# A change to a kernel

A Trainium2 kernel in raw Bass. Each change is traced through the code before it is run; then its result is given, and at the end why.

## The inputs

From the reference program:

~~~python
D_MODEL = 1024
BATCH = 1
SEQ = 256
DEPTH = 1
ATT_HEADS = 8
ATT_KV_HEADS = 2
ATT_HEAD_DIM = 64
ATT_GROUP = ATT_HEADS // ATT_KV_HEADS
WINDOW = 128
BLOCK = 128
ML_HEADS = 4
ML_HEAD_DIM = 128
ML_CHUNK = 64
CONV_WIDTH = 4
MEM_LEN = 256
X_HEADS = 4
X_HEAD_DIM = 128
N_GROUPS = 4
EXPERTS_PER_GROUP = 8
N_EXPERTS = N_GROUPS * EXPERTS_PER_GROUP
TOP_K = 2
D_EXPERT = 512
MOE_BLOCK = 128
EPS = 1e-6
ATT_Q = ATT_HEADS * ATT_HEAD_DIM
ATT_KV = ATT_KV_HEADS * ATT_HEAD_DIM
ML_W = ML_HEADS * ML_HEAD_DIM
MIX_WIDTH = ATT_Q + ML_W
IN_SPLITS = [ATT_Q, ATT_KV, ATT_KV, 2 * ML_W, ML_W, ML_W, 2 * ML_HEADS]
IN_COLS = sum(IN_SPLITS)
IN_OFFSETS = [int(v) for v in np.cumsum(IN_SPLITS)[:-1]]
DEPTH_2 = 2
N_MIXERS = 4
D_FF = 2816
REL_BUCKETS = 32
REL_MAX_DIST = 2048
REL_HEADS = 8
A_HEADS = 8
A_HEAD_DIM = D_MODEL // A_HEADS
IDX_HEADS = 8
IDX_DIM = 64
TOPK_MAX = 256
Q_BLOCK = 128
A_IN = 3 * D_MODEL + IDX_HEADS * IDX_DIM + IDX_DIM + IDX_HEADS
B_CHUNK = 128
B_GROUPS = 8
def setup_inputs(seed=0):
    out = dict(first_inputs(seed))
    for name, value in second_inputs(seed + 1).items():
        if name != "x":
            out[name + "_2"] = value
    return out
def setup_inputs(seed=0):
    import zlib
    import numpy as np
    out = dict(_drawn_inputs(seed))
    spreads = {}
    factors = {'norm_cross': 8.0,
     'norm_mem': 4.162,
     'b_router_group': 16.131,
     'b_router_expert': 4.452,
     'b_b_in_2': 4.06,
     'b_ln_g_2': 3.416,
     'b_ln_b_2': 8.0,
     'norm_ffn': 3.106,
     'b_b_sp_2': 3.334}
    for name, (base, spread) in spreads.items():
        noise = np.random.default_rng([zlib.crc32(name.encode()), seed]).standard_normal(out[name].shape)
        drawn = base * np.exp(spread * noise) if base else spread * noise
        out[name] = __import__('jax').numpy.asarray(drawn.astype(out[name].dtype))
    for name, factor in factors.items():
        out[name] = (out[name] * factor).astype(out[name].dtype)
    return out
~~~

## The kernel

This version passes the check below. Parts that the changes do not touch are left out, as marked.

~~~python
import itertools
import numpy as np
import concourse.bass as bass
from concourse import mybir
from contextlib import ExitStack
F32 = mybir.dt.float32
F32R = mybir.dt.float32r
I32 = mybir.dt.int32
ALU = mybir.AluOpType
ACT = mybir.ActivationFunctionType
AX = mybir.AxisListType
# ... lines 12 to 26 stand in the diff
T = range(2)
def head_at(n):
    return 2 * (n % 4) + n // 4
def shape_constants():
# ... lines 31 to 33 left out
    def put(name, a):
        o, n = CONST_AT[name]
        c[:, o:o + n] = a.reshape(128, n)
# ... lines 37 to 42 left out
    put("causal", np.stack([np.where(s <= p + 128 * t, 0.0, NEG) for t in range(2)], 1))
    put("iota", np.broadcast_to(np.arange(32), (128, 32)))
    put("places", np.broadcast_to(np.arange(256), (128, 256)))
    put("before", np.broadcast_to(np.arange(32) - 64, (128, 32)))
# ... lines 47 to 53 stand in the diff
        d = 255 - j
        b = d if d < 16 else min(31, 16 + int(np.log(d / 16.0) / np.log(128.0) * 16))
# ... lines 56 to 60 left out
    def up(self, name):
        assert name not in self.now, name
        self.n += self.step
        self.now[name] = self.n
        return self.sem, self.step
    def at(self, name):
        assert not self.known or name in self.known, name
        return self.sem, self.known.get(name, self.step)
# ... lines 69 to 72 left out
def weight_parts():
# ... lines 74 to 77 left out
    def pair(name, at, c0, u0, n):
# ... lines 79 to 83 left out
    def ffn(name, i, j):
# ... lines 85 to 110 left out
    def both(kind, j, blocks):
# ... lines 112 to 114 left out
    rows, columns = ((0, 0), (512, 0)), ((0, 0), (0, 512))
# ... lines 116 to 151 left out
    buffer, left, after, extra = {}, {}, {}, {}
# ... lines 153 to 159 left out
        after[j] = None
# ... lines 161 to 174 left out
    at, oldest = {}, list(OPEN)
# ... lines 176 to 180 left out
    return at, sorted(RINGS, key=lambda p: (oldest.index(RINGS[p]), p))
# ... lines 182 to 186 left out
class Kernel:
    def __init__(self, nc, ctx, a, out, counts):
        self.nc, self.a, self.out = nc, a, out
        self.base = -(-nc.sbuf_base // 32) * 32
        self.signals, self.counts = {}, counts
# ... lines 192 to 194 left out
        self.first, self.memory, self.cross, self.moe, self.f0, self.A, self.f1, self.f2, self.B, self.f3, self.end = [
            Stage(make, n) for n in STAGES]
        self.rest = Stage(make, "rest")
        self.w_hi, self.w_lo, self.w_used = make("w_hi"), make("w_lo"), make("w_used")
        self.d = {n: make("d_" + n, 16) for n in LANDINGS}
        self.parts, self.at = weight_parts()
        first, f0 = self.at["moe"], self.at["f0"]
        place, ring = expert_places(first, f0 - first)
# ... lines 203 to 205 left out
        self.before_it, last = {}, {}
# ... lines 207 to 215 left out
        self.buffer, self.left, self.after, self.extra = split_plan(split, self.at["a_out"])
        for x in range(SPLIT):
            self.left[f0 + x] = max(i for i in self.expert if place[i] in SPLITS)
        at = self.place
        self.cst = at("cst", 0, KEPT_W)
        self.gcol = at("gcol", 1832, 128)
        self.rows = at("rows", 1960, 128)
        self.X = at("X", 2088, 2, 1024)
        self.xtmp = at("xtmp", 4136, 2, 512)
        self.small = at("small", 5160, 512)
        self.ring = at("ring", 5672, RING, PART)
        self.XT = (at("XTh", 15912, 8, 256, dtype=F32R), at("XTl", 17960, 8, 256, dtype=F32R))
        self.wh = at("wh", 20008, SPLIT, PART, dtype=F32R)
        self.wl = at("wl", 26152, SPLIT, PART, dtype=F32R)
# ... lines 230 to 232 left out
        self.toep = nc.dram_tensor("toep", (8, 128, 512), F32, kind="Internal").ap()
# ... lines 234 to 240 stand in the diff
        self.tiny_at = 0
        tiny = self.tiny
        self.sink, self.bgate, self.brout = tiny(8), tiny(8), tiny(36)
        self.rtab, self.mhalf, self.ss, self.rstd = tiny(8), tiny(8), tiny(2), tiny(2)
        self.mx, self.dn, self.esk, self.lf, self.gi, self.ga = [tiny(16) for _ in range(6)]
        self.M, self.em, self.sq = tiny(8), tiny(8), tiny(8)
# ... lines 247 to 253 stand in the diff
        here = self.here
        self.MT = (here("MTh", 0, 8, 256, dtype=F32R), here("MTl", 2048, 8, 256, dtype=F32R))
        self.mem, self.memg = here("mem", 4096, 2, 1024), here("memg", 6144, 2, 1024)
        self.xs1, self.gmix = here("xs1", 8192, 2, 1024), here("gmix", 10240, 1024)
# ... lines 258 to 276 left out
        self.warm = here("warm", 20512, 128)
# ... lines 278 to 282 left out
        self.PT = [here(f"PT{x}", 256 * x, 256, dtype=F32R) for x in T]
        self.sg, self.hr_ = here("sg", 512, 512), here("hrows", 1024, 512)
        self.hT_ = here("hTs", 1536, 4, 128)
        self.sqm = here("sqm", 2048, 1024)
        self.gffn = here("gffn", 3072, 1024)
        self.y = (here("yh", 2048, 1024, dtype=F32R), here("yl", 3072, 1024, dtype=F32R))
        self.gfin = here("gfin", 13344, 1024)
        self.Z, self.none = at("Z", 4648, 4, 32), at("none", 4912, 64)
        self.rt, self.both = here("rt", 6080, 2, 36), at("both", 4848, 2, 32, dtype=F32R)
        self.lists2 = at("ints2", 4976, 64, dtype=I32)
        self.six2, self.gix2 = self.lists2[:, 0:32], self.lists2[:, 32:64]
        self.wr, self.wrg_flat = here("wr", 20512, 8, 36), at("wrg", 4648, 384)
        self.wrg = self.wrg_flat[:, 0:288].rearrange("p (k n) -> p k n", n=36)
        self.xgT = (here("xgT0", 4096, 8, 128), here("xgT1", 5120, 8, 128))
        self.Rk, self.H = at("Rk", 4136, 4, 128, dtype=F32R), at("H", 4648, 2, 128)
        self.rest_Rk, self.H0 = here("rest_Rk", 5120, 4, 128, dtype=F32R), here("H0", 5632, 2, 128)
        self.odp, self.odg = here("odp", 5888, 4, 16, dtype=F32R), here("odg", 5952, 4, 32)
        self.o12p = here("o12p", 20512, 4, 16)
        self.wk = here("wk", 20512, 4, 2, 32)
        self.ints, self.tok = here("ints", 20776, 72, dtype=I32), here("tok", 20848, 16)
# ... lines 303 to 309 stand in the diff
        self.yy = [here(f"yy{x}", 1024 * x, 1024) for x in range(4)]
# ... lines 311 to 336 left out
    def place(self, name, o, *dims, dtype=F32):
# ... lines 338 to 340 left out
    def here(self, name, o, *dims, dtype=F32):
        return self.place(name, A0 + o, *dims, dtype=dtype)
    def const(self, name):
        o, n = CONST_AT[name]
        return self.cst[:, o:o + n]
    def tiny(self, n):
        o, self.tiny_at = self.tiny_at, self.tiny_at + n
        assert self.tiny_at <= 512
        return self.small[:, o:o + n]
    def bank(self, b, n=512, o=0):
        return self.PS[:, b * 512 + o:b * 512 + o + n]
    def gate_bank(self, m, h, c, t):
        return 4 + 2 * t + c % 2 if m is self.f0 else 4 - h + 2 * (c % 2) + t
    def col(self, name, k=0, n=1):
        o = GAIN[name] + k
        return self.gcol[:, o:o + n]
# ... lines 357 to 369 left out
    def pieces(self, i):
        n, b = self.parts[i][0] * self.parts[i][1], self.buffer[i]
        both = (self.wh[:, b, :], self.wl[:, b, :]) if b < SPLIT else self.more_a
        return [x[:, 0:n] for x in both]
    def weights(self, i):
        return [x.rearrange("p (k n) -> p k n", n=self.parts[i][1]) for x in self.pieces(i)]
def wide(x, n, m):
    return x.unsqueeze(2).broadcast_to([128, n, m])
def opened(k, place, h):
    m, c, co = k.first, k.cross, k.at["co"]
    return {"ua": ((k.w_lo.at(co - 2),), (k.w_lo.at(co - 1),)), "ub": ((m.s.at("hq1"),), (c.pe.at("xt1.1"), c.s.at("sq1"))),
            "uc": ((c.pe.at("qt1"),), (m.pe.at("ht1"), m.v.at("kc3"))), "ud": ((c.pe.at("sc1.1"),), (c.pe.at("pt1"),)),
# ... lines 382 to 388 stand in the diff
    for place, h in some:
        i = k.at["moe"] + OPEN.index(place)
        for ready in opened(k, place, h):
            sp.wait_ge(*ready)
# ... lines 393 to 443 left out
def rows_of(pe, o, xt, kx, t, w, kw, c0, c1, first, final):
    return three(pe, o, [x[:, kx, 128 * t:128 * t + 128] for x in xt], [x[:, kw, c0:c1] for x in w], first, final)
# ... lines 446 to 448 left out
def add_rows(v, k, m, name, t, nn, b, scale=None):
    xv = k.X[:, t, 512 * nn:512 * nn + 512]
    if scale is None:
        v.tensor_tensor(xv, k.bank(b), xv, ALU.add).then_inc(*m.v.up(name))
    else:
        v.scalar_tensor_tensor(xv, k.bank(b), scale, xv, ALU.mult, ALU.add).then_inc(*m.v.up(name))
def entry_bank(h, t, nn):
    return h + 2 * t + nn if isinstance(h, int) else h[2 * t + nn]
def enter_half(pe, k, m, t, nn, h, xg=None):
# ... lines 458 to 461 left out
        mm = pe.transpose(k.bank(entry_bank(h, t, nn), 128, 128 * j), src[:, t, o:o + 128], k.ident)
    mm.then_inc(*m.pe.up(f"xt{t}.{nn}"))
def enter_tensor(pe, k, m, t, h, xg=None):
    for nn in T:
        enter_half(pe, k, m, t, nn, h, xg)
def enter_gain(v, k, m, t, nn, ready, landed=None, gain=None, xg=None, x=None):
    if (t, nn) == (0, 0):
        v.wait_ge(*(k.d["gain"].at(m.name) if landed is None else landed))
    v.wait_ge(*ready)
# ... lines 471 to 473 left out
def enter_high(s, k, m, t, h, xt=None, halves=T):
    for nn in halves:
        s.wait_ge(*m.pe.at(f"xt{t}.{nn}"))
        s.activation((k.XT if xt is None else xt)[0][:, 4 * nn:4 * nn + 4, 128 * t:128 * t + 128],
                     k.bank(entry_bank(h, t, nn)).rearrange("p (k i) -> p k i", k=4), ACT.Copy).then_inc(
            *m.s.up(f"xh{t}.{nn}"))
def enter_scalar(s, k, m, t, h, ready, xg=None):
    enter_high(s, k, m, t, h)
# ... lines 482 to 498 stand in the diff
                 accum_out=k.ss[:, t:t + 1]).then_inc(*m.s.up(f"sq{t}"))
def enter_low(v, k, m, t, h, xt=None, halves=T):
    for nn in halves:
        hi, lo = [x[:, 4 * nn:4 * nn + 4, 128 * t:128 * t + 128] for x in (k.XT if xt is None else xt)]
        v.wait_ge(*m.s.at(f"xh{t}.{nn}"))
        v.tensor_tensor(lo, k.bank(entry_bank(h, t, nn)).rearrange("p (k i) -> p k i", k=4), hi.bitcast(F32),
                        ALU.subtract).then_inc(*m.v.up(f"xl{t}.{nn}"))
# ... lines 506 to 508 left out
def enter_mean(v, k, m, t, ss=None, rstd=None):
    ss, rstd = (k.ss, k.rstd) if ss is None else (ss, rstd)
    v.wait_ge(*m.s.at(f"sq{t}"))
    v.tensor_scalar(rstd[:, t:t + 1], ss[:, t:t + 1], 1.0 / 1024, 1e-6, ALU.mult, ALU.add).then_inc(
        *m.v.up(f"ms{t}"))
def enter_gpsimd(g, k, m, rstd=None):
    rstd = k.rstd if rstd is None else rstd
# ... lines 516 to 524 left out
        for kk in range(k0, k1):
# ... lines 526 to 539 left out
def deep_tail(pe, k, m, i, xt, nk, h, nxt):
    p0 = nk // 2 - 3
    for t in T:
        for p in range(p0, p0 + 3):
# ... lines 544 to 546 left out
            for nn in T:
                for j in range(2):
                    kk = 2 * p + j
# ... lines 550 to 557 left out
def tail_vector(v, k, m, i, h, nxt, scale=None):
    for t in T:
        for nn in T:
# ... lines 561 to 592 left out
def rows_part(pe, k, i, xt, p, nparts, jobs):
    pe.wait_ge(*k.w_lo.at(i))
    w = k.weights(i)
    for b, t, c0, c1 in jobs:
        for j in range(4):
            kk = 4 * p + j
# ... lines 599 to 624 left out
def warm(pe, k, left, right, b, n):
    for _ in range(n):
        pe.matmul(k.bank(b, 128), lhsT=left, rhs=right, start=True, stop=True)
def first_tensor(pe, k):
    m, PS, bank, XT, MT, M = k.first, k.PS, k.bank, k.XT, k.MT, k.memory
# ... lines 630 to 636 left out
        for kk in range(k0, k1):
# ... lines 638 to 661 left out
        mm = pe.matmul(bank(3, 128, 128 * t), lhsT=k.ones, rhs=k.diag[:, t, :], start=True, stop=True)
# ... lines 663 to 677 left out
        mm = pe.transpose(bank(3, 8, 256 + 8 * t), k.gT[0:8, 128 * t:128 * t + 128], k.ident[0:8, 0:8])
# ... lines 679 to 712 left out
        mm = pe.matmul(bank(7, 128, 128 * t), lhsT=k.ones, rhs=k.diagm[:, t, :], start=True, stop=True)
# ... lines 714 to 733 left out
        mm = pe.matmul(PS[0:4, 3584:3840], lhsT=nlf[:, j, :], rhs=k.upper[:, j, :], start=False, stop=j == 1)
# ... lines 735 to 742 left out
        mm = pe.matmul(PS[:, 2048 + 256 * h:2304 + 256 * h], lhsT=k.sel[:, 128 * h:128 * h + 128], rhs=k.crow,
                       start=True, stop=True)
# ... lines 745 to 757 left out
        mm = pe.matmul(PS[:, 256 * h:256 * h + 256], lhsT=k.cv[:, h, 128:256], rhs=k.cv[:, 4 + h, :], start=True,
                       stop=True)
# ... lines 760 to 771 left out
    em, st = m.v.at("em1"), m.s.at("sT0")
# ... lines 773 to 822 left out
    def query(p, t):
# ... lines 824 to 827 left out
        for j in range(4):
            kk = 4 * p + j
# ... lines 830 to 876 left out
# ... lines 877 to 903 stand in the diff
    v.memset(k.warm, 0.0).then_inc(*m.v.up("warm"))
    v.memset(k.mhalf, -0.5)
    def scaled(t):
        for nn in T:
# ... lines 908 to 931 left out
        for nn in T:
# ... lines 933 to 1024 left out
    m4, e4, d4 = [[x[:, 4 * t:4 * t + 4] for t in T] for x in (k.M, k.em, k.dn)]
# ... lines 1026 to 1163 left out
    v.memset(k.wrg_flat[:, 288:384], 0.0)
# ... lines 1165 to 1176 stand in the diff
    s.dma_start(k.rows[0:8, :], a["conv_b"][0].rearrange("(k p) -> k p", p=128)).then_inc(*k.d["rows"].up("convb"))
# ... lines 1178 to 1207 left out
    s.activation(ga3, ga3, ACT.Exp, scale=-1.0).then_inc(*m.s.up("gexp"))
# ... lines 1209 to 1212 left out
    def exps(t):
# ... lines 1214 to 1216 left out
        for h in range(8):
            o = 8 * t + h
            ex = s.activation(k.L[t][:, h, :], k.L[t][:, h, :], ACT.Exp, bias=k.mx[:, o:o + 1],
                              accum_out=k.dn[:, o:o + 1])
# ... lines 1221 to 1236 left out
    for t in T:
        s.wait_ge(*m.v.at(f"att{t}"))
        s.activation(k.junk1[:, 512 * t:512 * t + 512], k.att[:, t, :], ACT.Square,
                     accum_out=k.ssa[:, t:t + 1]).then_inc(*m.s.up(f"asq{t}"))
# ... lines 1241 to 1248 left out
    for t in T:
        e4 = k.em[:, 4 * t:4 * t + 4]
# ... lines 1251 to 1254 left out
        s.activation(e4, e4, ACT.Exp, scale=-1.0).then_inc(*m.s.up(f"em{t}"))
# ... lines 1256 to 1269 left out
    for t in T:
        s.wait_ge(*m.v.at(f"hv{t}"))
        for h in range(4):
            o = 512 * t + 128 * h
            sq = s.activation(k.junk2[:, o:o + 128], k.hm[:, t, 128 * h:128 * h + 128], ACT.Square,
                              accum_out=k.sq[:, 4 * t + h:4 * t + h + 1])
# ... lines 1276 to 1297 left out
    for t in T:
        for h in range(4):
# ... lines 1300 to 1302 left out
            s.activation(k.Lc[:, t, h, :], PS[:, o:o + 256], ACT.Exp, bias=k.mx[:, 4 * t + h:4 * t + h + 1],
                         scale=k.r128[:, t:t + 1], accum_out=k.dn[:, 8 + 4 * t + h:9 + 4 * t + h]).then_inc(
                *c.s.up(f"ex{t}.{h}"))
    def high(t):
        s.wait_ge(*c.pe.at(f"o{t}"))
        s.activation(XT[0][:, 0:4, 128 * t:128 * t + 128], bank(t).rearrange("p (h s) -> p h s", h=4),
                     ACT.Copy).then_inc(*c.s.up(f"oh{t}"))
    high(0)
    s.wait_ge(*c.pe.at("pt1"))
    s.activation(k.pcT[:, 1].rearrange("p a b -> p (a b)"), PS[:, 3072:4096], ACT.Copy).then_inc(*c.s.up("pT1"))
    high(1)
# ... lines 1314 to 1319 stand in the diff
    g.dma_start(k.hot, a["hot"][0:32]).then_inc(*k.d["rel"].up("hot"))
# ... lines 1321 to 1330 left out
    g.dma_start(k.attg, a["norm_att_out"].broadcast_to([128, 512])).then_inc(*k.d["ga"].up("ga"))
# ... lines 1332 to 1353 left out
def first_sync(sp, k):
# ... lines 1355 to 1361 left out
    sp.dma_start(k.X[:, 1, :], a["x"][0, 128:256, :]).then_inc(*k.d["x1"].up(1))
    load_part(sp, k, 2)
    ones = CONST_AT["iota"][0]
    sp.dma_start(k.cst[:, ones:KEPT_W], a["cst"][:, ones:KEPT_W]).then_inc(*k.d["ones"].up("ones"))
    load_part(sp, k, 3)
    sp.dma_start(k.gmem, a["norm_mem"].broadcast_to([128, 1024])).then_inc(*k.d["gmem"].up("gmem"))
    sp.dma_start(k.mem, a["mem"][0].rearrange("(t p) n -> p t n", p=128)).then_inc(*k.d["mem"].up("mem"))
    load_part(sp, k, 4)
    sp.dma_start(k.cst[:, 128:ones], a["cst"][:, 128:ones]).then_inc(*k.d["cst"].up("cst"))
    for i in range(5, k.at["moe"]):
# ... lines 1372 to 1413 stand in the diff
        for x in range(4):
            o = 128 * (4 * q + x)
            for t in T:
                mm = pe.matmul(k.bank(2 + q, 128, 128 * x), lhsT=k.X[:, t, o:o + 128], rhs=H[:, t, :], start=t == 0,
                               stop=t == 1)
        mm.then_inc(*m.pe.up(f"xt{j}.{q}g"))
# ... lines 1420 to 1424 left out
        mm = pe.matmul(k.bank(2, 16), lhsT=k.Rk[:, q, :], rhs=k.odp[:, q, :], start=q == 0, stop=q == 3)
# ... lines 1426 to 1429 left out
        mm = pe.matmul(k.bank(3, 32), lhsT=k.Rk[:, q, :].bitcast(F32), rhs=k.odg[:, q, :], start=q == 0, stop=q == 3)
# ... lines 1431 to 1435 left out
        mm = pe.matmul(out, lhsT=k.rest_Rk[:, q, :], rhs=od[:, q], start=q == 0, stop=q == 3)
    mm.then_inc(*m.pe.up(p + "slots"))
def experts_tensor(pe, k):
    m, bank = k.moe, k.bank
# ... lines 1440 to 1464 left out
    def combine(j, nn):
        for x, ready in ((0, m.s.at(f"yh{j}.{nn}")), (1, m.v.at(f"yl{j}.{nn}"))):
            pe.wait_ge(*ready)
# ... lines 1468 to 1471 left out
                    mm.then_inc(*m.pe.up(f"c{t}.{nn}"))
# ... lines 1473 to 1486 stand in the diff
            pe.wait_ge(*m.s.at(f"hc{j - 1}"))
# ... lines 1488 to 1503 left out
        for kk in range(k0, k1):
# ... lines 1505 to 1537 left out
    pe.wait_ge(*k.w_lo.at(i + 1))
# ... lines 1539 to 1541 left out
    rows(1, 4, 8).then_inc(*k.w_used.up(i + 1))
# ... lines 1543 to 1620 stand in the diff
        *m.v.up(p + "Rk"))
def slots_lists(v, k, m, lists, p=""):
    v.wait_ge(*m.pe.at(p + "slots"))
    n = lists.shape[1]
    v.tensor_scalar(k.none[:, 0:n], k.bank(2, n), 0.0, float(NONE), ALU.is_equal, ALU.mult).then_inc(*m.v.up(p + "none"))
    v.wait_ge(*m.v.at(p + "none"))
    v.scalar_tensor_tensor(lists, k.bank(2, n), -1.0, k.none[:, 0:n], ALU.add, ALU.add).then_inc(*m.v.up(p + "lists"))
def seats_first(s, k, j):
    s.wait_ge(*k.moe.pe.at(f"xt{j}.0g"))
# ... lines 1630 to 1635 stand in the diff
                    wide(k.col("ffn", 4, 4), 4, 128), ALU.mult).then_inc(*k.moe.v.up(f"xc{j}.1g"))
def tokens_out(v, k, j):
    m = k.moe
    if j > 1:
        v.wait_ge(*m.pe.at(f"xt{j - 1}.1g"))
    for t in T:
        v.tensor_scalar(k.H[:, t, :], k.Rk[:, t, :].bitcast(F32), k.o12p[:, t, j:j + 1], None, ALU.mult).then_inc(
            *m.v.up(f"Ha{j}.{t}"))
    for t in T:
        v.wait_ge(*m.v.at(f"Ha{j}.{t}"))
        v.scalar_tensor_tensor(k.H[:, t, :], k.Rk[:, 2 + t, :].bitcast(F32), k.o12p[:, 2 + t, j:j + 1], k.H[:, t, :],
                               ALU.mult, ALU.add).then_inc(*m.v.up(f"H{j}.{t}"))
def experts_vector(v, k):
    m, bank = k.moe, k.bank
# ... lines 1650 to 1707 left out
def gates_vector(v, k):
    m = k.moe
    g1, e1, g2 = k.st[:, 0:2], k.st[:, 2:4], k.st[:, 4:6]
# ... lines 1711 to 1713 left out
    v.reciprocal(g2, g2).then_inc(*m.v.up("gr"))
    v.wait_ge(*m.s.at("ed"))
    v.tensor_scalar(g1, e1, 1.0, None, ALU.add).then_inc(*m.v.up("ga"))
    v.wait_ge(*m.v.at("ga"))
    v.reciprocal(g1, g1).then_inc(*m.v.up("gb"))
    v.wait_ge(*m.v.at("gb"))
    v.tensor_tensor(g1, g1, g2, ALU.mult).then_inc(*m.v.up("gc"))
    v.wait_ge(*m.v.at("gc"))
    v.tensor_tensor(e1, e1, g1, ALU.mult).then_inc(*m.v.up("gd"))
def moe_scalar(s, k):
# ... lines 1724 to 1737 stand in the diff
    def high(j, nn):
# ... lines 1739 to 1741 left out
        s.activation(k.y[0][:, 512 * nn:512 * nn + 512], bank(2 + nn), ACT.Copy,
                     scale=k.gseat[:, j:j + 1]).then_inc(*m.s.up(f"yh{j}.{nn}"))
    def turned(j):
# ... lines 1745 to 1747 left out
        s.activation(k.hT_.rearrange("p k i -> p (k i)"), bank(1), ACT.Copy).then_inc(*m.s.up(f"hc{j}"))
# ... lines 1749 to 1754 left out
        s.activation(k.sg, bank(0), ACT.Silu, scale=k.rseat[:, j:j + 1]).then_inc(*m.s.up(f"si{j}"))
# ... lines 1756 to 1788 left out
def experts_gpsimd(g, k):
# ... lines 1790 to 1793 left out
    g.dma_start(k.gfin, k.a["norm_final"].rearrange("(a n) -> a n", a=1).broadcast_to([128, 1024])).then_inc(
        *k.d["gf"].up("gf"))
ROUNDS = [(b, e, 32 * b + e) for b in T for e in range(32)]
# ... lines 1797 to 1804 stand in the diff
                pe.wait_ge(*m.v.at("od1"))
# ... lines 1806 to 1813 left out
        for q in T:
            for x in T:
                pe.wait_ge(*k.d["rest_w"].at((n, q, x)))
                for j in range(4):
                    kk = 4 * x + j
# ... lines 1819 to 1835 left out
        for nn in T:
# ... lines 1837 to 1840 left out
def rest_vector(v, k):
    m, bank = k.rest, k.bank
    xT, odd = k.yr[:, 1, :], k.df[:, 0:4]
# ... lines 1844 to 1851 left out
            v.tensor_scalar(odd, k.rk, 512.0, -512.0, ALU.is_ge, ALU.mult).then_inc(*m.v.up("odd"))
            v.wait_ge(*m.v.at("odd"))
            v.scalar_tensor_tensor(k.rk, k.rk, -float(SEATS), odd, ALU.add, ALU.add).then_inc(*m.v.up("rk0"))
# ... lines 1855 to 1955 left out
    v.tensor_tensor(k.rstd, k.ss2, k.r1, ALU.mult).then_inc(*m.v.up("rs"))
# ... lines 1957 to 1984 left out
        late = m is k.f0 and c == 1
# ... lines 1986 to 2052 left out
        for nn in range(2):
# ... lines 2054 to 2075 left out
    m, PS, XT, bank = k.A, k.PS, k.XT, k.bank
# ... lines 2077 to 2081 left out
        mm = pe.matmul(bank(3, 128, 128 * t), lhsT=k.ones, rhs=k.diag[:, t, :], start=True, stop=True)
# ... lines 2083 to 2085 left out
    for kk in range(8):
        mm = cols_of(pe, k, 2, XT, kk, k.weights(i + 4), kk, 0, 72, kk == 0, kk == 7)
# ... lines 2088 to 2101 left out
        mm = pe.transpose(bank(3, 8, 8 * t), k.ki[64:72, 128 * t:128 * t + 128], k.ident[64:72, 64:72])
# ... lines 2103 to 2165 left out
        nn = p // 2
# ... lines 2167 to 2188 left out
    m, PS, XT, bank = k.A, k.PS, k.XT, k.bank
# ... lines 2190 to 2213 left out
    v.tensor_scalar(k.wi, bank(3, 16), 8 ** -0.5 / 8, None, ALU.mult).then_inc(*m.v.up("wi"))
# ... lines 2215 to 2279 left out
    def logits(t, x):
        p, hs = f"{t}.{x}", A_HEADS[t][x]
        sc = PS[:, 2048 * t:2048 * t + 8 * A_W[t]].rearrange("p (h s) -> p h s", h=8)
        v.wait_ge(*m.pe.at("sc" + p))
        v.wait_ge(*k.d["bt"].at(1))
        v.scalar_tensor_tensor(k.La[t][:, hs], sc[:, hs], 128 ** -0.5, k.BT[t][:, hs], ALU.mult, ALU.add).then_inc(
            *m.v.up("La" + p))
        v.wait_ge(*m.v.at("La" + p))
        v.tensor_reduce(m8[t][:, hs], k.La[t][:, hs], AX.X, ALU.max).then_inc(*m.v.up("Lm" + p))
        v.wait_ge(*m.v.at("Lm" + p))
        v.tensor_scalar(m8[t][:, hs], m8[t][:, hs], -1.0, None, ALU.mult).then_inc(*m.v.up("Ln" + p))
# ... lines 2291 to 2319 left out
    for nn in T:
# ... lines 2321 to 2336 left out
    m, PS, XT = k.A, k.PS, k.XT
# ... lines 2338 to 2400 left out
    m, bank, XT = k.B, k.bank, k.XT
# ... lines 2402 to 2412 left out
        mm = pe.matmul(bank(3, 128, 128 * t), lhsT=k.ones, rhs=k.diagb[:, t, :], start=True, stop=True)
# ... lines 2414 to 2460 left out
    m, bank = k.B, k.bank
# ... lines 2462 to 2636 left out
    most = pe.value_load(k.most[0:1, :])
# ... lines 2638 to 2654 left out
    most = v.value_load(k.most[0:1, :])
# ... lines 2656 to 2693 left out
    for nn, total in enumerate((k.ss, k.ss2)):
# ... lines 2695 to 2767 left out
    arrays.update(in_cst=cst, in_hot=hot, in_zero=np.zeros((1, 1024), np.float32), in_wt=packed_weights(inputs))
    counts = {}
# ... lines 2770 to 2774 left out
        counts = build(nc, a, out, counts)
    r = _run(nc, [arrays], core_ids=[0])
    return r.results[0]["out_0"]
~~~

## The check

Each version is built for the chip and then run in the instruction-level simulator with its race detector on. The run must end, and the outputs must be finite and agree with the reference within bounds. A version can fail by a data race, a semaphore race, a deadlock, NaN or inf, wrong values, a read of memory that it has not written, or a refusal by the build. The simulator fills memory that was never written with NaN and refuses most reads of bytes that still belong to an earlier tile. The race detector takes semaphore waits and drains, with what follows from them, as order. Queue order serves between TensorE's matmuls and transposes, except in the row-tile case below; on another engine it does not order a compute instruction's write after an earlier compute instruction's read, whatever the distance. It also counts as data races, when nothing orders them, two engines on one PSUM bank and 32-partition quadrant, reads included; two matmuls from different row tiles of one tiling mode into one bank and quadrant; and two Pool instructions in which different Q7 cores both read or both write the same 16 partitions, the cores being counted from each operand's start partition. A wait on an engine's compute instruction covers its earlier compute instructions. Most reads of SBUF or PSUM bytes last written under another tensor's name are refused, padding included.

## Change 1, to the kernel above

~~~diff
--- before.py
+++ after.py
@@ -12,15 +12,16 @@
 NEG = -1.0e30
 NONE = 100000
 GONE = -3.0e38
+NEVER, FOUND = 3.0e38, 3.2e38
 RING = 5
 SPLIT = 3
 PART = 2048
 CONST_AT = {"ident": (0, 128), "upper": (128, 512), "eye": (640, 512), "causal": (1152, 512),
             "iota": (1664, 32), "ones": (1696, 128), "alibi": (1828, 2048), "places": (3876, 256),
-            "before": (4132, 32), "slot": (4164, 8), "ranks": (4172, 128), "odd": (4300, 32)}
-CONST_W = 4332
+            "before": (4132, 32), "slot": (4164, 8), "ranks": (4172, 128), "odd": (4300, 64)}
+CONST_W = 4364
 KEPT_W = 1828
-LATE_AT, LATE_W = 3876, 456
+LATE_AT, LATE_W = 3876, 488
 SEATS = 64
 PAIRS = range(16)
 GAIN = {"convb": 0, "convw": 8, "ffn": 40}
@@ -47,7 +48,7 @@
     put("slot", np.concatenate([128 * np.arange(4), 128 * (np.arange(4) % 2)])[None, :] + p + 1)
     put("ones", np.ones((128, 128)))
     put("ranks", np.broadcast_to(np.concatenate([np.arange(64) + 1, np.arange(64) + 513]), (128, 128)))
-    put("odd", np.broadcast_to(4 * (np.arange(32) % 2), (128, 32)))
+    put("odd", np.broadcast_to(4 * (np.arange(64) % 2) * (np.arange(64) < 32), (128, 64)))
     hot = np.zeros((36, 512), np.float32)
     hot[32:36] = np.repeat(np.eye(4), 128, 1)
     for j in range(256):
@@ -234,7 +235,7 @@
         self.ident, self.iota, self.ones = [self.const(n) for n in ("ident", "iota", "ones")]
         late = self.cst[:, CONST_AT["eye"][0]:CONST_AT["eye"][0] + LATE_W]
         self.late, self.places, self.before, self.slot = late, late[:, 0:256], late[:, 256:288], late[:, 288:296]
-        self.ranks, self.odd = late[:, 296:424], late[:, 424:456]
+        self.ranks, self.odd = late[:, 296:424], late[:, 424:488]
         self.upper = self.const("upper").rearrange("p (j s) -> p j s", j=2)
         self.eye = self.const("eye").rearrange("p (j s) -> p j s", j=2)
         self.causal = self.const("causal").rearrange("p (t s) -> p t s", t=2)
@@ -247,7 +248,9 @@
         self.st, self.df, self.rk = tiny(16), tiny(6), tiny(4)
         self.ss2, self.r1 = tiny(2), tiny(2)
         self.ssm, self.rstdm, self.rh, self.ssa, self.ra, self.r128 = [tiny(2) for _ in range(6)]
-        self.wi, self.best, self.rk0 = tiny(16), tiny(8), tiny(4)
+        self.wi, self.best, self.rk0 = tiny(16), tiny(8), tiny(4).rearrange("p (t x) -> p t x", t=2)
+        self.top = tiny(64).rearrange("p (n t x) -> p n t x", n=4, t=2)
+        self.gh = tiny(16).rearrange("p (t x) -> p t x", t=2)
         self.bst, self.mv, self.nmu = tiny(72), tiny(4), tiny(2)
         self.gx = tiny(8).rearrange("p (t g) -> p t g", t=2)
         self.silu0 = tiny(1)
@@ -303,7 +306,7 @@
         self.gseat = here("gseat", 20864, 32)
         self.rseat, self.most = self.gseat[:, 16:32], self.ints[:, 64:65]
         self.upper_r = at("upper_r", 4136, 2, 256, dtype=F32R)
-        self.xcol = at("xcol", 15912, 8, 256)
+        self.xcol = (at("xcol0", 16936, 4, 256), at("xcol1", 18984, 4, 256))
         self.yr = here("yr", 2048, 2, 1024)
         self.rest_x, self.gs = at("rest_x", 17960, 1024), at("gs", 18984, 512)
         self.od = at("od", 19496, 2, 4, 32, dtype=F32R)
@@ -382,7 +385,7 @@
             "ue": ((k.w_lo.at(co),), (k.w_lo.at(co + 1),)), "uf": ((k.w_lo.at(co - 3),), (c.pe.at("o1"),)),
             "ug": ((k.w_used.at(co - 1),), (k.w_used.at(co),)), "uh": ((k.w_used.at(co + 1),), (k.w_used.at(co - 1),)),
             "ui": ((k.w_used.at(co),), (k.w_used.at(co + 1),)),
-            "uj": ((k.moe.pe.at("lg"),), (k.w_used.at(co + 1),))}[place][h]
+            "uj": ((k.moe.pe.at("lg"),), (k.moe.pe.at("lg"),))}[place][h]
 def load_half(sp, k, i, h, signal):
     sp.dma_start(k.unit_half(i, h), k.part_in(i)[:, PART * h:PART * h + PART]).then_inc(*signal)
 def fill_places(sp, k, some):
@@ -482,17 +485,28 @@
     enter_squares(s, k, m, t, ready, xg)
 def plain_half(pe, k, t, nn):
     pe.wait_ge(*k.cross.v.at(f"xx{t}.{nn}"))
+    if t:
+        pe.wait_ge(*k.moe.s.at(f"xc0.{nn}"))
     for j in range(4):
         o = 512 * nn + 128 * j
-        mm = pe.transpose(k.bank(2 * t + nn, 128, 128 * j), k.X[:, t, o:o + 128], k.ident)
+        mm = pe.transpose(k.bank(nn, 128, 128 * j), k.X[:, t, o:o + 128], k.ident)
     mm.then_inc(*k.moe.pe.up(f"xt{t}.{nn}"))
 def plain_copy(s, k, t, nn):
     s.wait_ge(*k.moe.pe.at(f"xt{t}.{nn}"))
-    s.activation(k.xcol[:, 4 * nn:4 * nn + 4, 128 * t:128 * t + 128],
-                 k.bank(2 * t + nn).rearrange("p (k i) -> p k i", k=4), ACT.Copy).then_inc(*k.moe.s.up(f"xc{t}.{nn}"))
+    s.activation(k.xcol[nn][:, :, 128 * t:128 * t + 128],
+                 k.bank(nn).rearrange("p (k i) -> p k i", k=4), ACT.Copy).then_inc(*k.moe.s.up(f"xc{t}.{nn}"))
 def moe_squares(s, k, t):
     s.wait_ge(*k.cross.v.at(f"xx{t}.1"))
     s.activation(k.sqm, k.X[:, t, :], ACT.Square, accum_out=k.ss[:, t:t + 1]).then_inc(*k.moe.s.up(f"sq{t}"))
+def half_squares(s, k, nn):
+    o = slice(512 * nn, 512 * nn + 512)
+    s.wait_ge(*k.cross.v.at(f"xx1.{nn}"))
+    s.activation(k.sqm[:, o], k.X[:, 1, o], ACT.Square, accum_out=(k.ss, k.ss2)[nn][:, 1:2]).then_inc(
+        *k.moe.s.up(("sq1.0", "sq1")[nn]))
+def residual_in(s, k, t, nn):
+    s.wait_ge(*k.cross.v.at(f"xx{t}.{nn}"))
+    s.activation(k.bank(4 + 2 * t + nn), k.X[:, t, 512 * nn:512 * nn + 512], ACT.Copy).then_inc(
+        *k.moe.s.up(f"xp{t}.{nn}"))
 def enter_squares(s, k, m, t, ready, xg=None):
     s.wait_ge(*ready)
     s.activation((k.xg_ if xg is None else xg)[:, t, :], k.X[:, t, :], ACT.Square,
@@ -877,27 +891,28 @@
     cross_values(0)
     turn_p(1)
     i = k.at["co"]
-    def last(p, t):
-        if t == 0:
-            pe.wait_ge(*k.w_lo.at(i + p))
-        w = k.weights(i + p)
-        for nn in T:
-            for j in range(2):
-                kk = 2 * p + j
-                mm = rows_of(pe, bank(4 + 2 * t + nn), XT, kk, t, w, j, 512 * nn, 512 * nn + 512, kk == 0, kk == 3)
-            if p and (t, nn) != (1, 1):
-                mm.then_inc(*c.pe.up(f"d{t}.{nn}"))
-        if t:
-            mm.then_inc(*k.w_used.up(i + p))
     pe.wait_ge(*c.v.at("ol0"))
-    last(0, 0)
+    pe.wait_ge(*k.w_lo.at(i))
+    cross_out(pe, k, 0, 0)
     cross_values(1)
-    last(1, 0)
+    pe.wait_ge(*k.w_lo.at(i + 1))
+    cross_out(pe, k, 1, 0)
     pe.wait_ge(*c.v.at("ol1"))
-    last(0, 1)
+    cross_out(pe, k, 0, 1)
     for nn in T:
         plain_half(pe, k, 0, nn)
-    last(1, 1)
+    cross_out(pe, k, 1, 1, (0,))
+def cross_out(pe, k, p, t, columns=T):
+    c, i = k.cross, k.at["co"] + p
+    w = k.weights(i)
+    for nn in columns:
+        for j in range(2):
+            kk = 2 * p + j
+            mm = rows_of(pe, k.bank(4 + 2 * t + nn), k.XT, kk, t, w, j, 512 * nn, 512 * nn + 512, kk == 0, kk == 3)
+        if p and (t, nn) != (1, 1):
+            mm.then_inc(*c.pe.up(f"d{t}.{nn}"))
+    if t and 1 in columns:
+        mm.then_inc(*k.w_used.up(i))
 def first_vector(v, k):
     m, PS, bank, XT, M, c = k.first, k.PS, k.bank, k.XT, k.memory, k.cross
     i = k.at["in"]
@@ -1165,12 +1180,13 @@
     v.tensor_tensor(k.wrg, k.wr, wide(k.col("ffn", 0, 8), 8, 36), ALU.mult).then_inc(*k.moe.v.up("wrg"))
     split_lo(v, k, k.after[i])
     low(1)
-    i = k.at["co"]
-    for t in T:
-        for nn in T:
-            v.wait_ge(*(k.w_used.at(i + 1) if t and nn else c.pe.at(f"d{t}.{nn}")))
-            add_rows(v, k, c, f"xx{t}.{nn}", t, nn, 4 + 2 * t + nn)
-        enter_mean(v, k, k.moe, t)
+    for nn in T:
+        cross_added(v, k, 0, nn)
+    enter_mean(v, k, k.moe, 0)
+    cross_added(v, k, 1, 0)
+def cross_added(v, k, t, nn):
+    v.wait_ge(*(k.w_used.at(k.at["co"] + 1) if t and nn else k.cross.pe.at(f"d{t}.{nn}")))
+    add_rows(v, k, k.cross, f"xx{t}.{nn}", t, nn, 4 + 2 * t + nn)
 def first_scalar(s, k):
     m, PS, bank, a, XT, M, c = k.first, k.PS, k.bank, k.a, k.XT, k.memory, k.cross
     s.dma_start(k.gmix, a["norm_mix"].broadcast_to([128, 1024])).then_inc(*k.d["gmix"].up("gmix"))
@@ -1314,6 +1330,7 @@
     moe_squares(s, k, 0)
     for nn in T:
         plain_copy(s, k, 0, nn)
+    half_squares(s, k, 0)
 def first_gpsimd(g, k):
     m, a, M, c = k.first, k.a, k.memory, k.cross
     g.dma_start(k.rtab[0:32, :], a["rel_table_2"]).then_inc(*k.d["rel"].up("rtab"))
@@ -1372,42 +1389,53 @@
         load_part(sp, k, i)
 def moe_tensor(pe, k):
     m, bank = k.moe, k.bank
-    def logits(t, j0, j1):
-        for j in range(j0, j1):
-            if j % 4 == 0:
-                pe.wait_ge(*m.s.at(f"xc{t}.{j // 4}"))
-            mm = pe.matmul(bank(5 - t, 128), lhsT=k.xcol[:, j, 128 * t:128 * t + 128],
+    def logits(t, nn):
+        pe.wait_ge(*m.s.at(f"xc{t}.{nn}"))
+        for j in range(4 * nn, 4 * nn + 4):
+            mm = pe.matmul(bank(2 + t, 128), lhsT=k.xcol[nn][:, j % 4, 128 * t:128 * t + 128],
                            rhs=k.wrg_flat[:, 36 * j:36 * j + 128], start=j == 0, stop=j == 7)
-        return mm
+        if nn:
+            mm.then_inc(*m.pe.up(("lg0", "lg")[t]))
+    def ranks(t):
+        pe.matmul(bank(t, 64), lhsT=k.ones, rhs=k.odd, start=True, stop=False)
+        pe.wait_ge(*m.v.at(f"both{t}"))
+        for j in range(t + 1):
+            mm = pe.matmul(bank(t, 32), lhsT=k.upper_r[:, j, 128 * t:128 * t + 128], rhs=k.both[:, j, :],
+                           start=False, stop=j == t)
+        mm.then_inc(*m.pe.up(f"ranks{t}"))
+    pe.wait_ge(*m.v.at("wrg"))
+    logits(0, 0)
+    logits(0, 1)
     plain_half(pe, k, 1, 0)
-    pe.wait_ge(*m.v.at("wrg"))
-    logits(0, 0, 2)
+    cross_out(pe, k, 1, 1, (1,))
+    logits(1, 0)
     plain_half(pe, k, 1, 1)
-    logits(0, 2, 8).then_inc(*m.pe.up("lg0"))
-    logits(1, 0, 8).then_inc(*m.pe.up("lg"))
     pe.wait_ge(*k.d["late"].at("late"))
-    pe.matmul(bank(0, 64).rearrange("p (t x) -> p t x", t=2), lhsT=k.ones, rhs=k.odd.unsqueeze(1).broadcast_to([128, 2, 32]),
-              start=True, stop=False)
-    pe.wait_ge(*k.cross.v.at("xx1.1"))
-    for t, nn in ((1, 0), (1, 1), (0, 1), (0, 0)):
-        if (t, nn) == (0, 1):
-            pe.wait_ge(*m.v.at("rt0"))
-        if (t, nn) == (0, 0):
+    pe.wait_ge(*m.s.at("upper"))
+    pe.wait_ge(*m.s.at("xc1.0"))
+    ranks(0)
+    logits(1, 1)
+    first_tokens(pe, k, 0)
+    pe.wait_ge(*m.s.at("xc1.1"))
+    ranks(1)
+    for j in T:
+        mm = pe.matmul(bank(1, 32, 32), lhsT=k.upper_r[:, 0, 128:256], rhs=k.both[:, j, :], start=False, stop=j == 1)
+    mm.then_inc(*m.pe.up("counts"))
+    first_tokens(pe, k, 1)
+def first_tokens(pe, k, t):
+    m = k.moe
+    pe.wait_ge(*m.v.at(f"H0.{t}"))
+    for q in T:
+        if q and t == 0:
             pe.wait_ge(*m.v.at("rt1"))
-        pe.matmul(bank(4 + 2 * t + nn), lhsT=k.ident, rhs=k.X[:, t, 512 * nn:512 * nn + 512], start=True, stop=False)
-    pe.wait_ge(*m.s.at("upper"))
-    pe.wait_ge(*m.v.at("both"))
-    for t, j in ((0, 0), (1, 0), (1, 1)):
-        mm = pe.matmul(bank(0, 32, 32 * t), lhsT=k.upper_r[:, j, 128 * t:128 * t + 128], rhs=k.both[:, j, :],
-                       start=False, stop=(t, j) == (1, 1))
-    mm.then_inc(*m.pe.up("ranks"))
-    for j in range(2):
-        mm = pe.matmul(bank(1, 32), lhsT=k.upper_r[:, 0, 128:256], rhs=k.both[:, j, :], start=j == 0, stop=j == 1)
-    mm.then_inc(*m.pe.up("counts"))
-    warm(pe, k, k.ones, k.upper[:, 0, 0:128], 3, 6)
-    tokens_in(pe, k, 0)
+        for x in range(4):
+            o = 128 * (4 * q + x)
+            mm = pe.matmul(k.bank(2 + q, 128, 128 * x), lhsT=k.X[:, t, o:o + 128], rhs=k.H0[:, t, :],
+                           start=t == 0 and x == 0, stop=t == 1)
+        if t:
+            mm.then_inc(*m.pe.up(f"xt0.{q}g"))
 def tokens_in(pe, k, j):
-    m, H = k.moe, k.H0 if j == 0 else k.H
+    m, H = k.moe, k.H
     for t in T:
         pe.wait_ge(*m.v.at(f"H{j}.{t}"))
     for q in T:
@@ -1473,14 +1501,15 @@
         if j < 15 and nn:
             mm.then_inc(*m.pe.up(f"c{j}"))
     for j in PAIRS:
-        pe.wait_ge(*m.s.at(f"xc{j}.0g"))
+        pe.wait_ge(*(m.s if j else m.v).at(f"xc{j}.0g"))
         if j:
             pe.wait_ge(*m.s.at(f"si{j - 1}"))
         wide_part("gate", j, 0, 0)
         if j:
             turn_h(j - 1)
-        pe.wait_ge(*m.v.at(f"xc{j}.1g"))
+        pe.wait_ge(*(m.v if j else m.s).at(f"xc{j}.1g"))
         if j == 0:
+            pe.wait_ge(*m.s.at("xp1.1"))
             seats_tensor(pe, k)
         wide_part("gate", j, 1, 0)
         if j:
@@ -1543,78 +1572,93 @@
 def moe_vector(v, k):
     m, bank = k.moe, k.bank
     st, wk = k.st, k.wk
+    hit, el, o12 = wk[:, 0], wk[:, 1], wk[:, 2:4]
+    groups, best, pair, one = [k.top[:, n] for n in range(4)]
+    def chosen(t):
+        rt, p = k.rt[:, t, :], str(t)
+        v.wait_ge(*m.g.at("rs" + p))
+        v.wait_ge(*m.pe.at(("lg0", "lg")[t]))
+        v.scalar_tensor_tensor(rt, bank(2 + t, 36), k.rstd[:, t:t + 1], k.brout, ALU.mult, ALU.add).then_inc(
+            *m.v.up("rt" + p))
+        v.wait_ge(*m.v.at("rt" + p))
+        v.tensor_reduce(groups[:, t, 0:1], rt[:, 0:4], AX.X, ALU.max).then_inc(*m.v.up("g1" + p))
+        v.wait_ge(*m.v.at("g1" + p))
+        v.match_replace(k.gh[:, t], groups[:, t], rt[:, 0:8], FOUND).then_inc(*m.v.up("gh" + p))
+        v.wait_ge(*m.v.at("gh" + p))
+        v.scalar_tensor_tensor(el[:, t].rearrange("p (g x) -> p g x", g=4),
+                               k.gh[:, t, 0:4].unsqueeze(2).broadcast_to([128, 4, 8]), NEG,
+                               rt[:, 4:36].rearrange("p (g x) -> p g x", g=4), ALU.add, ALU.min).then_inc(
+            *m.v.up("el" + p))
+        v.wait_ge(*m.v.at("el" + p))
+        v.max(best[:, t], el[:, t]).then_inc(*m.v.up("best" + p))
+        v.wait_ge(*m.v.at("best" + p))
+        v.tensor_copy(pair[:, t, 0:2], best[:, t, 0:2]).then_inc(*m.v.up("pair" + p))
+        v.wait_ge(*m.v.at("pair" + p))
+        v.match_replace(hit[:, t], pair[:, t], el[:, t], FOUND).then_inc(*m.v.up("hit" + p))
+        v.wait_ge(*m.v.at("hit" + p))
+        v.tensor_scalar(k.both[:, t], hit[:, t], NEVER, None, ALU.is_gt).then_inc(*m.v.up("both" + p))
+    def first_seats(t):
+        v.wait_ge(*m.pe.at(f"ranks{t}"))
+        v.tensor_tensor(k.rk0[:, t], k.both[:, t, 0:2].bitcast(F32), bank(t, 2), ALU.mult).then_inc(*m.v.up(f"zc{t}"))
+        v.wait_ge(*m.v.at(f"zc{t}"))
+        v.tensor_tensor(k.H0[:, t].rearrange("p (x i) -> p x i", x=2), k.ranks.rearrange("p (x i) -> p x i", x=2),
+                        wide(k.rk0[:, t], 2, 64), ALU.is_equal).then_inc(*m.v.up(f"H0.{t}"))
+    def parted(t):
+        v.tensor_copy(one[:, t, 0:1], best[:, t, 0:1]).then_inc(*m.v.up(f"one{t}"))
+        v.wait_ge(*m.v.at(f"one{t}"))
+        v.match_replace(hit[:, t], one[:, t], el[:, t], FOUND).then_inc(*m.v.up(f"first{t}"))
+        v.wait_ge(*m.v.at(f"first{t}"))
+        v.tensor_scalar(o12[:, 0, t], hit[:, t], NEVER, None, ALU.is_gt).then_inc(*m.v.up(f"o1.{t}"))
+        v.wait_ge(*m.v.at(f"o1.{t}"))
+        v.tensor_tensor(o12[:, 1, t], k.both[:, t].bitcast(F32), o12[:, 0, t], ALU.subtract).then_inc(*m.v.up(f"o2.{t}"))
+    def ranked(t):
+        Z = k.Z.rearrange("p (q t) x -> p q t x", q=2)
+        v.wait_ge(*m.v.at(f"o2.{t}"))
+        v.tensor_tensor(Z[:, :, t], o12[:, :, t], bank(t, 32).unsqueeze(1).broadcast_to([128, 2, 32]),
+                        ALU.mult).then_inc(*m.v.up(f"oz{t}"))
+    v.memset(k.top, NEVER).then_inc(*m.v.up("never"))
+    v.wait_ge(*m.v.at("never"))
     v.wait_ge(*k.d["late"].at("late"))
-    for t in T:
-        v.wait_ge(*m.g.at(f"rs{t}"))
-        v.wait_ge(*m.pe.at(("lg0", "lg")[t]))
-        v.scalar_tensor_tensor(k.rt[:, t, :], bank(5 - t, 36), k.rstd[:, t:t + 1], k.brout, ALU.mult,
-                               ALU.add).then_inc(*m.v.up(f"rt{t}"))
-    g1, e1, g2, idx = st[:, 0:2], st[:, 2:4], st[:, 4:6], st[:, 6:8]
-    gl = k.rt[:, :, 0:4]
-    oh, ex = wk[:, 0, :, 0:4], k.gx
-    el, o1, o2 = wk[:, 1, :, :], wk[:, 2, :, :], wk[:, 3, :, :]
-    def first_hit(p, ready, vals, n, hit, best, mark=ALU.is_equal):
-        io, before = [x[:, 0:n].unsqueeze(1).broadcast_to([128, 2, n]) for x in (k.iota, k.before)]
-        v.wait_ge(*m.v.at(ready))
-        v.tensor_reduce(best, vals, AX.X, ALU.max).then_inc(*m.v.up(p + "a"))
-        v.wait_ge(*m.v.at(p + "a"))
-        v.tensor_tensor(hit, vals, wide(best, 2, n), ALU.is_equal).then_inc(*m.v.up(p + "b"))
-        v.wait_ge(*m.v.at(p + "b"))
-        v.scalar_tensor_tensor(hit, hit, -64.0, io, ALU.mult, ALU.add).then_inc(*m.v.up(p + "c"))
-        v.wait_ge(*m.v.at(p + "c"))
-        v.tensor_reduce(idx, hit, AX.X, ALU.min).then_inc(*m.v.up(p + "d"))
-        v.wait_ge(*m.v.at(p + "d"))
-        v.tensor_tensor(hit, wide(idx, 2, n), before, mark).then_inc(*m.v.up(p))
-    first_hit("grp", "rt1", gl, 4, oh, g1, ALU.not_equal)
-    v.tensor_tensor(ex, gl, wide(g1, 2, 4), ALU.subtract).then_inc(*m.v.up("gx"))
-    e4 = el.rearrange("p t (g x) -> p t g x", g=4)
-    r4 = k.rt[:, :, 4:36].rearrange("p t (g x) -> p t g x", g=4)
-    v.wait_ge(*m.v.at("grp"))
-    for t in T:
-        v.scalar_tensor_tensor(e4[:, t], oh[:, t].unsqueeze(2).broadcast_to([128, 4, 8]), NEG, r4[:, t], ALU.mult,
-                               ALU.add).then_inc(*m.v.up(("ea", "eb")[t]))
-    first_hit("top", "eb", el, 32, o1, g1)
-    v.wait_ge(*m.v.at("top"))
-    v.scalar_tensor_tensor(el, o1, NEG, el, ALU.mult, ALU.add).then_inc(*m.v.up("el2"))
-    first_hit("sec", "el2", el, 32, o2, e1)
-    v.wait_ge(*m.v.at("sec"))
-    v.tensor_tensor(k.both, o1, o2, ALU.add).then_inc(*m.v.up("both"))
-    v.tensor_tensor(e1, e1, g1, ALU.subtract).then_inc(*m.v.up("ed"))
-    o12 = wk[:, 2:4]
-    cum = bank(0, 64).rearrange("p (t x) -> p t x", t=2)
-    Z0 = wk[:, 1].rearrange("p t x -> p (t x)")[:, 0:8].rearrange("p (n x) -> p n x", x=2)
-    v.wait_ge(*m.pe.at("ranks"))
-    v.tensor_tensor(Z0.rearrange("p (q t) x -> p q t x", q=2), o12[:, :, :, 0:2],
-                    cum[:, :, 0:2].unsqueeze(1).broadcast_to([128, 2, 2, 2]), ALU.mult).then_inc(*m.v.up("oz0"))
-    v.wait_ge(*m.v.at("oz0"))
-    v.tensor_reduce(k.rk0, Z0, AX.X, ALU.add).then_inc(*m.v.up("rk0"))
-    v.wait_ge(*m.v.at("rk0"))
-    for t in T:
-        v.tensor_scalar(k.H0[:, t, :], k.ranks, k.rk0[:, t:t + 1], None, ALU.is_equal).then_inc(*m.v.up(f"Ha0.{t}"))
-    for t in T:
-        v.wait_ge(*m.v.at(f"Ha0.{t}"))
-        v.scalar_tensor_tensor(k.H0[:, t, :], k.ranks, k.rk0[:, 2 + t:3 + t], k.H0[:, t, :], ALU.is_equal,
-                               ALU.add).then_inc(*m.v.up(f"H0.{t}"))
+    chosen(0)
+    v.wait_ge(*m.s.at("sq1.0"))
+    v.tensor_scalar(k.rstd[:, 1:2], k.ss[:, 1:2], 1.0 / 1024, 1e-6, ALU.mult, ALU.add).then_inc(*m.v.up("ms1.0"))
+    cross_added(v, k, 1, 1)
+    v.wait_ge(*m.v.at("ms1.0"))
+    v.wait_ge(*m.s.at("sq1"))
+    v.scalar_tensor_tensor(k.rstd[:, 1:2], k.ss2[:, 1:2], 1.0 / 1024, k.rstd[:, 1:2], ALU.mult, ALU.add).then_inc(
+        *m.v.up("ms1"))
+    first_seats(0)
+    parted(0)
+    ranked(0)
+    chosen(1)
+    first_seats(1)
+    v.wait_ge(*m.pe.at("counts"))
+    v.tensor_reduce(k.df[:, 4:5], bank(1, 32, 32), AX.X, ALU.max).then_inc(*m.v.up("most0"))
+    v.wait_ge(*m.v.at("most0"))
+    v.tensor_copy(k.most, k.df[:, 4:5]).then_inc(*m.v.up("most"))
+    v.tensor_tensor(k.gx, k.rt[:, :, 0:4], groups[:, :, 0:1].broadcast_to([128, 2, 4]), ALU.subtract).then_inc(
+        *m.v.up("gx"))
+    v.tensor_tensor(st[:, 2:4], best[:, :, 1], best[:, :, 0], ALU.subtract).then_inc(*m.v.up("ed"))
+    parted(1)
+    v.wait_ge(*m.pe.at("xt0.0g"))
+    v.tensor_tensor(k.xgT[0][:, 0:4, :], bank(2).rearrange("p (k i) -> p k i", k=4), wide(k.col("ffn", 0, 4), 4, 128),
+                    ALU.mult).then_inc(*m.v.up("xc0.0g"))
     pairs = o12.rearrange("p q t (j x) -> p (q t) j x", x=2)
+    v.wait_ge(*m.v.at("o2.1"))
     v.tensor_tensor(k.o12p, pairs[:, :, :, 0], pairs[:, :, :, 1], ALU.add).then_inc(*m.v.up("o12p"))
+    ranked(1)
     v.wait_ge(*m.v.at("o12p"))
     v.tensor_tensor(k.odp, k.o12p, wide(k.slot[:, 4:8], 4, 16), ALU.mult).then_inc(*m.v.up("odp"))
-    v.tensor_tensor(k.Z.rearrange("p (q t) x -> p q t x", q=2), o12, cum.unsqueeze(1).broadcast_to([128, 2, 2, 32]),
-                    ALU.mult).then_inc(*m.v.up("oz"))
-    v.wait_ge(*m.v.at("oz"))
+    v.wait_ge(*m.v.at("oz0"))
+    v.wait_ge(*m.v.at("oz1"))
     v.tensor_reduce(k.rk, k.Z, AX.X, ALU.add).then_inc(*m.v.up("rk"))
-    v.wait_ge(*m.pe.at("counts"))
     slots_ranks(v, k, m, m.v.at("rk"), k.ranks, k.Rk)
-    v.tensor_reduce(k.df[:, 4:5], bank(1, 32), AX.X, ALU.max).then_inc(*m.v.up("most0"))
-    v.wait_ge(*m.v.at("most0"))
-    v.tensor_copy(k.most, k.df[:, 4:5]).then_inc(*m.v.up("most"))
     gates_vector(v, k)
     v.wait_ge(*m.v.at("gd"))
     v.tensor_tensor(k.odg[:, :, 0:16], k.o12p, wide(k.st[:, 0:4], 4, 16), ALU.mult).then_inc(*m.v.up("odg"))
     for q in T:
         v.tensor_tensor(k.odg[:, 2 * q:2 * q + 2, 16:32], k.o12p[:, 2 * q:2 * q + 2], wide(k.rstd, 2, 16),
                         ALU.mult).then_inc(*m.v.up(f"odr{q}"))
-    seats_second(v, k, 0)
 def slots_ranks(v, k, m, ready, ranks, out, p=""):
     v.wait_ge(*ready)
     v.tensor_tensor(out, ranks.unsqueeze(1).broadcast_to([128, 4, 128]), wide(k.rk, 4, 128), ALU.is_equal).then_inc(
@@ -1630,6 +1674,11 @@
     for x in range(4):
         one = s.activation(k.xgT[j % 2][:, x, :], k.bank(2, 128, 128 * x), ACT.Copy, scale=k.col("ffn", x))
     one.then_inc(*k.moe.s.up(f"xc{j}.0g"))
+def seats_zero(s, k):
+    s.wait_ge(*k.moe.pe.at("xt0.1g"))
+    for x in range(4):
+        one = s.activation(k.xgT[0][:, 4 + x, :], k.bank(3, 128, 128 * x), ACT.Copy, scale=k.col("ffn", 4 + x))
+    one.then_inc(*k.moe.s.up("xc0.1g"))
 def seats_second(v, k, j):
     v.wait_ge(*k.moe.pe.at(f"xt{j}.1g"))
     v.tensor_tensor(k.xgT[j % 2][:, 4:8, :], k.bank(3).rearrange("p (k i) -> p k i", k=4),
@@ -1724,14 +1773,18 @@
     m, PS = k.moe, k.PS
     ex, e1 = k.gx, k.st[:, 2:4]
     plain_copy(s, k, 1, 0)
-    moe_squares(s, k, 1)
+    residual_in(s, k, 0, 0)
+    half_squares(s, k, 1)
     plain_copy(s, k, 1, 1)
+    residual_in(s, k, 0, 1)
+    residual_in(s, k, 1, 0)
+    residual_in(s, k, 1, 1)
     s.wait_ge(*m.v.at("gx"))
     s.activation(ex, ex, ACT.Exp).then_inc(*m.s.up("gx"))
     s.wait_ge(*m.v.at("ed"))
     s.activation(e1, e1, ACT.Exp).then_inc(*m.s.up("ed"))
     s.activation(k.silu0, k.mhalf[:, 0:1], ACT.Silu)
-    seats_first(s, k, 0)
+    seats_zero(s, k)
 def experts_scalar(s, k):
     m, bank = k.moe, k.bank
     s.wait_ge(*m.v.at("gseat"))
@@ -1797,8 +1850,9 @@
 def rest_tensor(pe, k):
     m, bank = k.rest, k.bank
     xT = k.yr[:, 1, :]
-    pe.wait_ge(*k.moe.s.at("xc0.0g"))
-    pe.wait_ge(*k.moe.v.at("xc0.1g"))
+    pe.wait_ge(*k.moe.v.at("xc0.0g"))
+    pe.wait_ge(*k.moe.s.at("xc0.1g"))
+    pe.wait_ge(*k.moe.s.at("xp1.1"))
     for b, e, n in ROUNDS:
         if e == 0:
             if b == 0:
~~~

### Trace

1. Hunks in order.
   - Constants: NEVER/FOUND added. `odd` widens to 64, CONST_W is 4364, LATE_W 488.
   - Tiles: `rk0` is reshaped; `top` (64) and `gh` (16) are added in `small`. `xcol` splits into 16936..17960 and 18984..20008.
   - `opened`: `uj` half 1 waits on `lg` instead of `w_used(co+1)`.
   - `plain_half`/`plain_copy` use bank nn for both t. `half_squares` and `residual_in` (ScalarE into banks 4..7) are added.
   - `cross_out` replaces `last`, with its final column half moved into `moe_tensor`. `cross_added(1,1)` moves into `moe_vector`.
   - `moe_tensor`: logits go to banks 2 and 3. Ranks go per t to banks 0 and 1, counts to bank 1 columns 32..63, and pair-0 tokens to banks 2 and 3.
   - `moe_vector`: routing is done per t with `max`/`match_replace`, writing `both`, `wk`, `Z`, `H0`.
   - The engines of the `xc0.*g` signals swap, and the waits on them in `experts_tensor` and `rest_tensor` follow.

2. Constants and space. The late block is 256+32+8+8·16+64 = 488, and 3876+488 = 4364. On chip it takes 640..1128, inside `eye` (640..1152). `small` adds up, over the printed tiny calls, to 52+20+96+24+26+4+12+28+80+78+8+1 = 429, below the asserted 512.

3. Does `xcol` destroy XT rows that `cross_out(1,1,(1,))` still needs? That call reads kk 2 and 3 of both XT halves, that is 15912..16936 and 17960..18984. The new tiles lie in rows 4..7 of each half, so there is no overlap. `uj` presumably covers these bytes; both of its halves wait on `lg`, issued on PE after `cross_out(1,1,(1,))` and after the last logits. That ordering is sound for the bytes.

4. Bank 0/1 reuse. `plain_half(1,nn)` waits on `xc0.nn`, the ScalarE read of bank nn. `ranks(0)` into bank 0 waits on `xc1.0`, and `ranks(1)` into bank 1 waits on `xc1.1`. For the counts, the opening `bank(t, 64)` matmul with start=True writes zeros to columns 32..63 and sets their bits, so on the chip the start=False counts add onto 0. Bank 7's group opened in `cross_out(0,1)` stays alone there until kk=3, then `w_used(co+1)` releases `xx1.1`.

5. Banks 2/3. `logits(0)` writes bank 2 and VectorE reads it at `rt0`. `first_tokens(0)` reopens bank 2 after `H0.0`, which is later on VectorE. Bank 3 holds `logits(1)`, and q=1 waits for `rt1`. Each token group begins with start only at t=0, x=0; later columns find clear bits and overwrite, and on the chip t=1 adds. This matches the Trainium skill's PSUM page on `first_mm` clearing bits across a bank.

6. Residual by ScalarE. `residual_in` writes X into banks 4..7 after the `xx` reads. The bits there were set by the cross-output matmuls, and the PSUM page says ScalarE writes do not change them, so on the chip a following matmul without start adds on top. `experts_tensor` waits on `xp1.1` before `seats_tensor`. The combine lines are partly left out.

7. Routing arithmetic. `groups` holds the maximum plus seven NEVER values. `match_replace` turns the matching group logit into 3.2e38. Adding NEG and taking the minimum with the expert logit leaves the logit in the chosen group and about -1e30 elsewhere. `pair` holds the best two plus NEVERs; `hit > 3e38` marks both. Values are sound. NEVER is written by the `top` memset and waited on.

8. What else lives where `both` is written? `both` is `at("both", 4848, 2, 32, dtype=F32R)`, words 4848..4912. `wrg_flat` is `at("wrg", 4648, 384)`, words 4648..5032. Both are absolute places and the diff moves neither. So `both` lies on `wrg_flat` columns 200..263, and `both[:, 0]` on columns 200..231. Before the change, `both` was written only after `rt1`, hence after `lg`, the last reader of `wrg_flat`. That protection must be looked for again.

9. VectorE now, in `chosen(0)`: waits are `rs0`, then `lg0`, then its own chain rt0, g10, gh0, el0, best0, pair0, hit0, and then `v.tensor_scalar(k.both[:, t], hit[:, t], NEVER, ...)` increments `both0`. The only PE event in that chain is `lg0`. `cross_added(1,1)`, which waits for later PE work, comes after this write.

10. PE after `lg0`: `plain_half(1,0)`, `cross_out(1,1,(1,))`, `logits(1,0)`, `plain_half(1,1)`, `ranks(0)`, `logits(1,1)`. In `logits(1,0)` the rhs is `wrg_flat[:, 36j:36j+128]`:
    - j=0: columns 0..127
    - j=2: columns 72..199, just short
    - j=3: columns 108..235, which includes 200..231

    Its wait is `xc1.0` from ScalarE, which follows `xt1.0` and ScalarE work on `xx1.0`, none of it after `both0`. No wait puts this read before the write either, as VectorE waits only for `lg0`. The read at j=3 and the write of `both[:, 0]` are therefore unordered: a data race in SBUF.

11. Next reader: `ranks(0)` waits on `both0`, so `logits(1,1)` always runs after the write. Its j=5 reads columns 180..307, j=6 216..343, j=7 252..379. Real router weights in 200..231 (experts' columns of kk 5 and 6) are replaced by 0/1 marks, and the bytes now carry the name `both`. That read would be refused on any schedule, and the numbers would be wrong as well.

12. Does `Z` add to this? `Z` is at 4648..4776, and `ranked(0)` writes columns 0..31 and 64..95 of `wrg_flat` after `ranks0`. `logits(1,0)` is before `ranks(0)` on PE, and `logits(1,1)` reads from column 144 up, so `Z` is harmless.

13. Deadlock. PE now waits on `late` and `upper` before `lg`, and `uj` transfers wait on `lg`. The issuer of `late` is in left-out lines, so whether its queue holds a `uj` wait ahead of it cannot be seen. Among printed waits no cycle appears: `both0` needs `lg0`, and `xx1.1` needs `w_used(co+1)`, issued before `plain_half(1,1)`.

14. Weighing. The overlap of `both` with the still-needed `wrg_flat` is certain from printed addresses. Two forms follow: the unordered pair between `logits(1,0)` j=3 and `both0`, met at the second of those two accesses on any schedule, and the stale-name read in `logits(1,1)`, which comes after both of them. The race comes first, with the refused read as runner-up. The forecast is a failure by data race.

Verdict before the run: it fails with a data race (chance of passing: 4 in 100).

### Result

The version failed with a data race.

~~~text
RaceCondition: Single-core race (core 0)
WRITE(both_119) without proper synchronization with prior op READ(wrg_122) which is PE instruction #1059, but this WRITE is only synchronized with PE instructions through #1045.
Prior Instruction I-1405 :  PE Matmult out=[dt.float32@PS_set+1536:[[4096, 128], [1, 128]]] in=[dt.float32@wrg_122_set+108:[[384, 128], [1, 128]], dt.float32@xcol0_137_set+896:[[1024, 128], [1, 128]]] start_tensor_calc=False stop_tensor_calc=False tile_size=(128, 128) tile_position=(0, 0) 
Current Instruction I-12354 : DVE TensorScalarPtr wait:S[s_moe_vector]>=10 out=[dt.float32r@both_119_set:[[64, 128], [1, 32]]] in=[dt.float32@wk_132_set:[[256, 128], [1, 32]], 300000000000000000000000000000000000000] op0=AluOpType.is_gt reverse0=False op1=AluOpType.bypass reverse1=False apply_transpose=False is_tensor_scalar_addr=False is_scalar_tensor_tensor=False is_tensor_tensor_scan=False negate_second_output=False  update:S[s_moe_vector]++1
~~~

## Why change 1 failed

Another version passed the same check. Against the failing version (the hunks that bear on the fault; 8 others are left out):

~~~diff
--- before.py
+++ after.py
@@ -290,8 +291,8 @@
         self.gffn = here("gffn", 3072, 1024)
         self.y = (here("yh", 2048, 1024, dtype=F32R), here("yl", 3072, 1024, dtype=F32R))
         self.gfin = here("gfin", 13344, 1024)
-        self.Z, self.none = at("Z", 4648, 4, 32), at("none", 4912, 64)
-        self.rt, self.both = here("rt", 6080, 2, 36), at("both", 4848, 2, 32, dtype=F32R)
+        self.Z, self.none = here("Z", 5120, 4, 32), at("none", 4912, 64)
+        self.rt, self.both = here("rt", 6080, 2, 36), here("both", 5248, 2, 32, dtype=F32R)
         self.lists2 = at("ints2", 4976, 64, dtype=I32)
         self.six2, self.gix2 = self.lists2[:, 0:32], self.lists2[:, 32:64]
         self.wr, self.wrg_flat = here("wr", 20512, 8, 36), at("wrg", 4648, 384)
~~~

The message names the pair. DVE writes `both_119`, 32 wide, from `wk` with `is_gt`, and PE Matmult I-1405 reads `wrg_122_set+108`, 128 wide, into `PS_set+1536`, which is bank 3. That is `logits(1, 0)` at j=3, with 36·3=108 and columns 108..235. `both` starts at 4848 and `wrg` at 4648, so `both[:, 0]` covers columns 200..231.

The write in `chosen(0)` waits on `hit0`. The only PE signal that chain waits for directly is `lg0`, which comes before `logits(1, 0)`. #1045 is likely the matmul that signals `lg0`. In the earlier code `both` was written after `sec`, a chain that starts from `rt1` and therefore from `lg`, PE's last use of `wrg_flat`.

The rule comes from the message and the check: a write needs a wait that covers the earlier read by another engine. The Trainium skill's overview also calls unsynced access to the same memory a real hazard.

The repair's `here("both", 5248, ...)` takes `both` off `wrg`'s bytes. `Z` moves in the same hunk. This cures the overlap rather than silencing the check.

A chip would be harmed too. `ranks(0)` waits on `both0` ahead of `logits(1, 1)`, which would then multiply by 0/1 marks in place of router weights in columns 200..231 (not run).

The trace in hindsight. The forecast was right, by the right cause. Steps 8 to 10 decided it, and the j=3 read with base 108 is the very instruction in the message.

Step 3 is false: "reads kk 2 and 3 of both XT halves, that is 15912..16936 and 17960..18984". At 256 words a row, kk 2 and 3 are 16424..16936 and 18472..18984. The conclusion of no overlap still holds.

Step 11 is false in a detail: it calls columns 200..231 "experts' columns of kk 5 and 6". With 36 columns per kk and the four group columns first, 216..219 are group columns of kk 6. It also leaves out j=4, which reads columns 144..271 and so is the first read in `logits(1, 1)` to meet `both[:, 0]`.

Step 3 also guessed that `uj` "presumably covers these bytes". Step 13 left the issuer of `late`, and step 6 part of the combine, to left-out lines. The result does not settle those for this version.

The second fault named, the `wrg_flat` read after `both` has overwritten it, is gone from the passing version, since `both` moved.

To carry over. When a change splits a step per tile so that a result is written earlier, list every buffer that shares the result's fixed address, and check that each one's last reader is still covered by a wait before the new first write.
